# A change to a kernel

A Trainium2 kernel in raw Bass. Each change is traced through the code before it is run; then its result is given, and at the end why.

## The inputs

From the reference program:

~~~python
D_MODEL = 1024
BATCH = 1
SEQ = 512
DEPTH = 2
HGRN_HEADS = 4
HGRN_DIM = 128
HGRN_WIDTH = HGRN_HEADS * HGRN_DIM
CHUNK = 64
ATTN_HEADS = 8
KV_HEADS = 2
HEAD_DIM = 64
ATTN_WIDTH = ATTN_HEADS * HEAD_DIM
KV_WIDTH = KV_HEADS * HEAD_DIM
GROUP = ATTN_HEADS // KV_HEADS
WINDOW = 128
BLOCK = 128
ROPE_THETA = 500000.0
ROPE_DIM = HEAD_DIM // 4
MIX_WIDTH = HGRN_WIDTH + ATTN_WIDTH
IN_SIZES = (HGRN_WIDTH, HGRN_WIDTH, HGRN_WIDTH, HGRN_WIDTH,
            ATTN_WIDTH, KV_WIDTH, KV_WIDTH)
IN_WIDTH = sum(IN_SIZES)
IN_SPLITS = tuple(int(s) for s in np.cumsum(IN_SIZES)[:-1])
D_FF = 2816
N_MOD = 9
EPS = 1e-6
kernel_name = "hymba_hgrn2_swa_sink_macaron_adaln"
_drawn_inputs = setup_inputs
def setup_inputs(seed: int = 0) -> dict:
    key = jax.random.key(seed)
    ks = jax.random.split(key, 24)
    nrm = lambda k, shape, s: jax.random.normal(k, shape, jnp.float32) * s
    gain = lambda k, shape: 1.0 + nrm(k, shape, 0.05)
    x = nrm(ks[0], (BATCH, SEQ, D_MODEL), 1.0)
    c = nrm(ks[1], (BATCH, D_MODEL), 1.0)
    positions = (jnp.arange(SEQ, dtype=jnp.int32)[None, :]
                 + jax.random.randint(ks[2], (BATCH, 1), 0, 1024, dtype=jnp.int32))
    return {
        "x": x,
        "c": c,
        "positions": positions,
        "ada_w": nrm(ks[3], (DEPTH, D_MODEL, N_MOD * D_MODEL), 0.5 * D_MODEL ** -0.5),
        "ada_b": nrm(ks[4], (DEPTH, N_MOD * D_MODEL), 0.02),
        "norm_ffn1": gain(ks[5], (DEPTH, D_MODEL)),
        "ffn1_w_gate": nrm(ks[6], (DEPTH, D_MODEL, D_FF), D_MODEL ** -0.5),
        "ffn1_w_up": nrm(ks[7], (DEPTH, D_MODEL, D_FF), D_MODEL ** -0.5),
        "ffn1_w_down": nrm(ks[8], (DEPTH, D_FF, D_MODEL), D_FF ** -0.5),
        "norm_mix": gain(ks[9], (DEPTH, D_MODEL)),
        "w_in": nrm(ks[10], (DEPTH, D_MODEL, IN_WIDTH), D_MODEL ** -0.5),
        "lb_logits": nrm(ks[11], (DEPTH, HGRN_WIDTH), 1.0),
        "hgrn_norm": gain(ks[12], (DEPTH, HGRN_DIM)),
        "q_norm": gain(ks[13], (DEPTH, HEAD_DIM)),
        "k_norm": gain(ks[14], (DEPTH, HEAD_DIM)),
        "sinks": nrm(ks[15], (DEPTH, ATTN_HEADS), 1.0),
        "w_out": nrm(ks[16], (DEPTH, MIX_WIDTH, D_MODEL), MIX_WIDTH ** -0.5),
        "norm_ffn2": gain(ks[17], (DEPTH, D_MODEL)),
        "ffn2_w_gate": nrm(ks[18], (DEPTH, D_MODEL, D_FF), D_MODEL ** -0.5),
        "ffn2_w_up": nrm(ks[19], (DEPTH, D_MODEL, D_FF), D_MODEL ** -0.5),
        "ffn2_w_down": nrm(ks[20], (DEPTH, D_FF, D_MODEL), D_FF ** -0.5),
    }
def setup_inputs(seed=0):
    import zlib
    import numpy as np
    out = dict(_drawn_inputs(seed))
    spreads = {}
    factors = {'norm_ffn1': 4.685,
     'hgrn_norm': 5.781,
     'q_norm': 8.0,
     'k_norm': 8.0,
     'sinks': 200.0,
     'norm_ffn2': 5.28}
    for name, (base, spread) in spreads.items():
        noise = np.random.default_rng([zlib.crc32(name.encode()), seed]).standard_normal(out[name].shape)
        drawn = base * np.exp(spread * noise) if base else spread * noise
        out[name] = __import__('jax').numpy.asarray(drawn.astype(out[name].dtype))
    for name, factor in factors.items():
        out[name] = (out[name] * factor).astype(out[name].dtype)
    return out
~~~

## The kernel

This version passes the check below. Parts that the changes do not touch are left out, as marked.

~~~python
from contextlib import ExitStack
import numpy as np
import concourse.bass as bass
from concourse import mybir
ALU = mybir.AluOpType
ACT = mybir.ActivationFunctionType
F32 = mybir.dt.float32
F32R = mybir.dt.float32r
I32 = mybir.dt.int32
AX_X = mybir.AxisListType.X
P = 128
DEPTH = 2
D = 1024
T = 512
KD = D // P
NT = T // P
F = 2816
FT = F // P
HH, HD = 4, 128
AH, KVH, AD = 8, 2, 64
QK = AH + KVH
ROPE_HALF = AD // 8
ROPE_THETA = 500000.0
N_MOD = 9
EPS = 1e-6
IN_TILES = 22
LEVELS = 7
NEG = -1e30
TWO_PI = float(2 * np.pi)
TWO_PI_PARTS = (6.28125, 4058 / 2.0 ** 21, 3.0199159795074593e-07)
PI_BELOW = 3.1415925
MAGIC = 1.5 * 2.0 ** 23
GU = 2 * FT
DN = 2 * KD
HALF = FT // 2
P_GU1, P_DN1 = 0, GU
P_IN = P_DN1 + DN
P_OUT = P_IN + IN_TILES
P_GU2 = P_OUT + KD
P_DN2 = P_GU2 + GU
PANELS = P_DN2 + DN
WIDE = HALF * P
C_ADAB, C_NORM = 0, N_MOD * KD
C_LB = C_NORM + 3 * KD
C_HNORM = C_LB + HH
C_C = C_HNORM + 1
N_COLS = C_C + KD
ADA_STEPS, ADA_RING = 16, 4
ADA_EARLY = 2
ADA_MID = N_MOD - ADA_EARLY
IN_ORDER = [4, 5, 6, 7, 0, 1, 2, 3, 8, 9, 10, 11, 12, 13, 14, 15, 16, 17, 18, 19, 20, 21]
K_F, K_Q, K_V, K_G, K_AQ, K_AK, K_AV = "f", "q", "v", "g", "aq", "ak", "av"
KINDS = [K_Q] * 4 + [K_F] * 4 + [K_V] * 4 + [K_G] * 4 + [K_AQ] * 4 + [K_AK, K_AV]
TURNED = (K_V, K_AQ, K_AK, K_AV)
TURN_OF = {}
# ... lines 56 to 58 left out
TURNS = len(TURN_OF)
MIX_STEPS = []
# ... lines 61 to 74 left out
K_IDENT, K_AMASK, K_INVF, K_ONE, K_PER_D, K_PER_H, K_EPS = 0, 128, 384, 392, 393, 394, 395
K_COLS = 396
# ... lines 77 to 87 left out
def trunk_kernel(nc, a, out):
    ctx = ExitStack()
    with ctx:
        place = [16512]
        def sb(name, shape, dt=F32, at=None):
            n = int(np.prod(shape[1:])) * 4
            off = place[0] if at is None else at
            if at is None:
                place[0] += (n + 31) // 32 * 32
            return nc.alloc_sbuf_tensor_at(name, shape, dt, offset=off)
        UNIT = T * 4
# ... lines 99 to 104 left out
        ada_at = place[0]
        ada_raw = sb("ada_raw", [P, ADA_RING, T])
        ada_acc = sb("ada_acc", [P, D])
        region = place[0]
# ... lines 109 to 120 left out
        const = sb("const", [P, K_COLS])
        lmask = sb("lmask", [P, LEVELS, P], I32)
        qkw = sb("qkw", [P, QK, AD])
        cols = sb("cols", [P, DEPTH, N_COLS])
        lower = sb("lower", [P, DEPTH, HH])
        one_minus_lower = sb("one_minus_lower", [P, DEPTH, HH])
        mod = sb("mod", [P, N_MOD, KD])
        scale_col = sb("scale_col", [P, KD])
        gate_col = sb("gate_col", [P, KD])
        cact = sb("cact", [P, KD])
# ... lines 131 to 138 left out
        assert place[0] <= 229344, place[0]
        def unit(name, shape, first):
            return sb(name, shape, F32, at=region + first * UNIT)
        x_rows = unit("x_rows", [P, NT, D], 0)
        col_rows = unit("col_rows", [P, DEPTH, P], 8)
        rope_tmp = unit("rope_tmp", [P, 4, NT, ROPE_HALF], 9)
        pos_i = sb("pos_i", [P, NT], I32, at=region + 10 * UNIT)
        pos_f = unit("pos_f", [P, NT], 11)
        lb_tmp = unit("lb_tmp", [P, 4 + DEPTH, HH], 12)
        q_t = unit("q_t", [P, HH, T], 0)
        f_t = unit("f_t", [P, HH, T], 4)
        k_t = unit("k_t", [P, HH, T], 8)
# ... lines 151 to 168 left out
        bank = [ctx.enter_context(nc.psum_tensor(f"bank{i}", [P, T], F32)) for i in range(8)]
# ... lines 170 to 173 left out
        one = const[:, K_ONE:K_ONE + 1]
        def sem(name):
            return ctx.enter_context(nc.semaphore(name))
# ... lines 177 to 180 left out
        setup_act = sem("setup_act")
        angles = sem("angles")
        raw_in = [sem("raw_in0"), sem("raw_in1")]
        hi_ready = sem("hi_ready")
        lo_ready = sem("lo_ready")
        panel_used = sem("panel_used")
        ada_in = [sem(f"ada_in{i}") for i in range(ADA_RING)]
        ada_step = sem("ada_step")
        ada_cols = sem("ada_cols")
        mod_ready = sem("mod_ready")
# ... lines 191 to 194 left out
        setup_x = sem("setup_x")
        x_done = sem("x_done")
# ... lines 197 to 204 left out
        hf_done = sem("hf_done")
# ... lines 206 to 235 left out
        score_read = sem("score_read")
# ... lines 237 to 244 left out
        passed = sem("passed")
# ... lines 246 to 250 left out
        STARTS = [(lo_ready, 2), (panel_used, 2), (ada_step, ADA_RING), (silu_done, 2), (hid_done, 2), (x_done, 2),
                  (sum_done, 2), (h_lo_done, 2), (in_read, 2), (turn_done, 2), (turn_read, 2), (att_read, 2),
                  (asq_read, 1), (score_read, 2), (rot_done, 1)]
        def X(l, stage, d):
            return KD + l * 3 * KD + stage * KD + d
        def V(l, v):
            return ADA_EARLY + l * N_MOD + v
        N_SETUP = 2 + DEPTH * 7 + 3
        UNITS = HH * (LEVELS + 1)
        STEPS = 47
        w_gu = {P_GU1: (a["ffn1_w_gate"], a["ffn1_w_up"]), P_GU2: (a["ffn2_w_gate"], a["ffn2_w_up"])}
# ... lines 262 to 264 left out
        def _(sp):
            def load_in(dst, src):
                sp.dma_start(dst, src).then_inc(setup_in, 16)
            load_in(const[:], a["const"])
            load_in(lmask[:], a["lmask"].rearrange("p (v t) -> p v t", v=LEVELS))
            for l in range(DEPTH):
                for at, src, n in ((C_ADAB, a["ada_b"], N_MOD * KD), (C_NORM, a["norm_ffn1"], KD),
                                   (C_NORM + KD, a["norm_mix"], KD), (C_NORM + 2 * KD, a["norm_ffn2"], KD),
                                   (C_LB, a["lb_logits"], HH), (C_HNORM, a["hgrn_norm"], 1)):
                    load_in(col_rows[at:at + n, l, :], src[l].rearrange("(r p) -> r p", p=P))
                load_in(col_rows[C_C:C_C + KD, l, :], a["c"][0].rearrange("(r p) -> r p", p=P))
            sp.dma_start(pos_i[:], a["positions"][0].rearrange("(n p) -> p n", p=P), allow_slow_non_contiguous=True)\
              .then_inc(setup_in, 16)
            load_in(x_rows[:], a["x"][0].rearrange("(n p) d -> p n d", p=P))
            load_in(sinks[:].rearrange("p l h -> p (l h)"),
                    a["sinks"].rearrange("(o l) h -> o (l h)", o=1).to_broadcast([P, DEPTH * AH]))
            def load_panel(l, n, kind, i, slot):
                sp.wait_ge(lo_ready, l * PANELS + n + 1)
                if kind in w_gu:
                    src = w_gu[kind][slot % 2][bass.ds(l, 1), :, bass.ds(i * P, P)]
                    k = KD
                elif kind in w_dn:
                    d, half = i
                    src = w_dn[kind][bass.ds(l, 1), half * HALF * P:(half + 1) * HALF * P, bass.ds(d * P, P)]
                    k = HALF
                else:
                    src = (a["w_in"] if kind == P_IN else a["w_out"])[bass.ds(l, 1), :, bass.ds(i * P, P)]
                    k = KD
                dst = raw[:, slot % 2, 0:k * P].rearrange("p (k c) -> p k c", c=P)
                sp.dma_start(dst, src.rearrange("a (k p) c -> p (a k) c", p=P)).then_inc(raw_in[slot % 2], 16)
            def load_ada(layer, vec, v, s):
                half, k = s // KD, s % KD
                sp.wait_ge(ada_step, v * ADA_STEPS + s + 1)
                src = a["ada_w"][bass.ds(layer, 1), k * P:(k + 1) * P, bass.ds(vec * D + half * T, T)]
                sp.dma_start(ada_raw[:, s % ADA_RING, :], src.rearrange("a p c -> p (a c)"))\
                  .then_inc(ada_in[s % ADA_RING], 16)
            for v in range(ADA_EARLY):
                for s in range(ADA_STEPS):
                    load_ada(0, v, v, s)
            def gate_up_loads(l, base, i, ada=None):
                for q in range(4):
                    if ada is not None:
                        layer, vec, v = ada
                        for s in range(4 * q, 4 * q + 4):
                            load_ada(layer, vec, v, s)
                    load_panel(l, base + 4 * i + q, base, 2 * i + q // 2, q)
            with sp.Fori(0, DEPTH) as l:
                sp.wait_ge(rot_done, l + 1)
                sp.dma_start(qkw[:, 0:AH, :], a["q_norm"][bass.ds(l, 1)].unsqueeze(1).to_broadcast([P, AH, AD]))\
                  .then_inc(row_in, 16)
                sp.dma_start(qkw[:, AH:QK, :], a["k_norm"][bass.ds(l, 1)].unsqueeze(1).to_broadcast([P, KVH, AD]))\
                  .then_inc(row_in, 16)
                for base, n_ada, first in ((P_GU1, ADA_MID, True), (P_GU2, ADA_EARLY, False)):
                    if not first:
                        for i in range(IN_TILES):
                            load_panel(l, P_IN + i, P_IN, IN_ORDER[i], i)
                        with sp.Fori(0, KD // 2) as i:
                            for q in range(2):
                                load_panel(l, P_OUT + 2 * i + q, P_OUT, 2 * i + q, q)
                    gate_up_loads(l, base, 0)
                    if not first:
                        sp.wait_ge(score_read, (l + 1) * 4 * NT + 2)
                        sp.sem_inc(passed, 1)
                    with sp.Fori(0, n_ada) as i:
                        if first:
                            gate_up_loads(l, base, i + 1, (l, i + ADA_EARLY, V(l, i)))
                        else:
                            gate_up_loads(l, base, i + 1, (DEPTH - 1, i, V(l, i + ADA_MID)))
                    with sp.Fori(n_ada + 1, FT // 2) as i:
                        gate_up_loads(l, base, i)
                    with sp.Fori(0, KD // 2) as i:
                        for q in range(4):
                            load_panel(l, base + GU + 4 * i + q, base + GU, (2 * i + q // 2, q % 2), q)
            sp.wait_ge(out_sb, KD)
            sp.dma_start(out[0].rearrange("(n p) d -> p n d", p=P), x_rows[:]).then_inc(stored, 16)
            sp.wait_ge(stored, 16)
        @block.scalar
        def _(act):
# ... lines 343 to 348 left out
            def square_tile(l, stage, d, slot):
                act.wait_ge(x_done, X(l, stage, d) + 3)
                act.wait_ge(sum_done, X(l, stage, d) + 1)
                nc.scalar.activation(sq[:, slot % 2, :], x[:, bass.ds(d, 1), :].rearrange("p a t -> p (a t)"), ACT.Square)\
                    .then_inc(sq_done, 1)
            act.wait_ge(setup_cols, DEPTH)
            nc.scalar.activation(cact[:], cols[:, 0, C_C:C_C + KD], ACT.Silu).then_inc(setup_act, 1)
            for d in range(KD):
                square_tile(0, -1, d, d)
            act.wait_ge(angles, 1)
            nc.scalar.activation(lb_tmp[:, 4:4 + DEPTH], lb_tmp[:, 4:4 + DEPTH], ACT.Exp).then_inc(setup_act, 1)
            act.wait_ge(angles, 2)
            nc.scalar.activation(sin_t[:], rope_tmp[:, 0], ACT.Sin).then_inc(setup_act, 1)
            nc.scalar.activation(cos_t[:], rope_tmp[:, 0], ACT.Sin, scale=0.5).then_inc(setup_act, 1)
            def norm(l, n):
                vec = (0, 3, 6)[n]
                act.wait_ge(ms_done, l * 3 + n + 1)
                nc.scalar.activation(root[:], bank[6][:, 0:NT], ACT.Sqrt, bias=eps).then_inc(root_done, 1)
                act.wait_ge(inv_done, l * 3 + n + 1)
                for k in range(KD):
                    at = l * (3 * KD) + n * KD + k
                    act.wait_ge(xn_done, at + 1)
                    act.wait_ge(h_lo_done, at + 1)
                    nc.scalar.activation(hidf[:, k % 2, :], sil[:, k % 2, :], ACT.Identity,
                                         bias=mod[:, vec, k:k + 1], scale=scale_col[:, k:k + 1]).then_inc(hf_done, 1)
                    act.wait_ge(hf_done, at + 1)
                    nc.scalar.activation(h_hi[:, k, :], hidf[:, k % 2, :], ACT.Copy).then_inc(h_hi_done, 1)
            def silu_tile(l, ffn, f, slot):
                at = l * (2 * FT) + ffn * FT + f
                act.wait_ge(panel_used, l * PANELS + (P_GU1, P_GU2)[ffn] + 2 * f + 3)
                act.wait_ge(hid_done, at + 1)
                nc.scalar.activation(sil[:, slot, :], bank[2 * slot][:], ACT.Silu).then_inc(silu_done, 1)
            def hidden_hi(l, ffn, f, slot):
# ... lines 382 to 384 left out
            def gate_up(l, ffn, i, last=False):
                base = (P_GU1, P_GU2)[ffn]
                for q in range(4):
                    split_hi(l, base + 4 * i + q + 2, HALF if last and q >= 2 else KD, q)
                    if q % 2 == 0:
                        silu_tile(l, ffn, 2 * i + q // 2, q // 2)
                    else:
                        hidden_hi(l, ffn, 2 * i + q // 2, q // 2)
            def down(l, ffn, i, after):
                base = (P_DN1, P_DN2)[ffn]
                for q in range(4):
                    if q < 2 or after:
                        split_hi(l, base + 4 * i + q + 2, HALF if q < 2 else after, q)
                    if q % 2:
                        square_tile(l, 2 * ffn, 2 * i + q // 2, q // 2)
            def ffn_phase(l, ffn):
                norm(l, 2 * ffn)
                with act.Fori(0, FT // 2 - 1) as i:
                    gate_up(l, ffn, i)
                gate_up(l, ffn, FT // 2 - 1, last=True)
                with act.Fori(0, KD // 2 - 1) as i:
                    down(l, ffn, i, HALF)
                down(l, ffn, KD // 2 - 1, (KD, 0)[ffn])
# ... lines 408 to 435 left out
                def hroot(_):
                    act.wait_ge(oms_done, (l + 1) * HH)
                    nc.scalar.activation(o_root[:], bank[7][:, 0:HH * NT], ACT.Sqrt, bias=eps).then_inc(oroot_done, 1)
# ... lines 439 to 490 left out
        def _(pe):
            def product(dst, wslot, k, act_hi, act_lo, k0=0, first=True, last=True, ready=None):
                for kt in range(k):
                    hi = w_hi[:, wslot, kt * P:(kt + 1) * P]
                    lo = w_lo[:, wslot, kt * P:(kt + 1) * P]
                    if ready is not None:
                        ready(kt)
                    nc.tensor.matmul(dst, hi, act_hi[:, k0 + kt, :], start=first and kt == 0, stop=False)
                    nc.tensor.matmul(dst, hi, act_lo[:, k0 + kt, :], start=False, stop=False)
                    mm = nc.tensor.matmul(dst, lo, act_hi[:, k0 + kt, :], start=False, stop=last and kt == k - 1)
                mm.then_inc(panel_used, 1)
                return mm
            pe.wait_ge(setup_in, N_SETUP * 16)
            for l in range(DEPTH):
                nc.tensor.transpose(bank[l][:, 0:N_COLS], col_rows[0:N_COLS, l, :], ident[0:N_COLS, 0:N_COLS])\
                    .then_inc(setup_pe, 1)
            for d in range(KD):
                pe.wait_ge(x_done, d + 1)
                for n in range(NT):
                    mm = nc.tensor.transpose(bank[4 + d % 2][:, n * P:(n + 1) * P], x_rows[:, n, d * P:(d + 1) * P], ident)
                mm.then_inc(setup_x, 1)
            def ada_columns(v):
                pe.wait_ge(ada_step, v * ADA_STEPS + ADA_STEPS + ADA_RING)
                for m in range(KD):
                    mm = nc.tensor.matmul(bank[7][:, m:m + 1], ada_acc[:, m * P:(m + 1) * P], one, start=True, stop=True)
                mm.then_inc(ada_cols, 1)
            for v in range(ADA_EARLY):
                ada_columns(v)
            def norm(l, n):
                pe.wait_ge(sum_done, X(l, n - 1, 0) + KD + 2)
                for c in range(NT):
                    mm = nc.tensor.matmul(bank[6][:, c:c + 1], ssum[:, c * P:(c + 1) * P], per_d, start=True, stop=True)
                mm.then_inc(ms_done, 1)
                pe.wait_ge(inv_done, l * 3 + n + 1)
                for c in range(NT):
                    mm = nc.tensor.matmul(bank[6][:, c * P:(c + 1) * P], inv[:, c:c + 1].to_broadcast([P, P]), ident,
                                          start=True, stop=True)
                mm.then_inc(rstd_done, 1)
            def gate_up(l, ffn, i, ada=None):
                base = (P_GU1, P_GU2)[ffn]
                for q in range(4):
                    f = 2 * i + q // 2
                    if ada is not None and q == 3:
                        ada_columns(ada)
                    pe.wait_ge(lo_ready, l * PANELS + base + 4 * i + q + 3)
                    pe.wait_ge(hid_done if q % 2 else silu_done, l * (2 * FT) + ffn * FT + f + 1)
                    ready = (lambda kt: pe.wait_ge(h_lo_done, l * (3 * KD) + 2 * ffn * KD + kt + 3)) if q == 0 else None
                    product(bank[q][:], q % 2, KD, h_hi, h_lo, ready=ready)
            def down(l, ffn, i, first):
                base = (P_DN1, P_DN2)[ffn]
                for q in range(4):
                    d = 2 * i + q // 2
                    pe.wait_ge(lo_ready, l * PANELS + base + 4 * i + q + 3)
                    if q % 2 == 0:
                        pe.wait_ge(x_done, X(l, 2 * ffn, d) + 1)
                    ready = None
                    if first and q < 2:
                        def ready(kt, q=q):
                            pe.wait_ge(hid_lo_done, l * (2 * FT) + ffn * FT + q * HALF + kt + 1)
                    product(bank[4 + q // 2][:], q % 2, HALF, hid_hi, hid_lo, k0=(q % 2) * HALF, first=q % 2 == 0,
                            last=q % 2 == 1, ready=ready)
            def ffn_phase(l, ffn):
                norm(l, 2 * ffn)
                n_ada = (ADA_MID, ADA_EARLY)[ffn]
                with pe.Fori(0, n_ada) as i:
                    gate_up(l, ffn, i, V(l, i + (0, ADA_MID)[ffn]))
                with pe.Fori(n_ada, FT // 2) as i:
                    gate_up(l, ffn, i)
                down(l, ffn, 0, True)
                with pe.Fori(1, KD // 2) as i:
                    down(l, ffn, i, False)
# ... lines 562 to 587 left out
                def level(v):
                    pe.wait_ge(kq_ready, l * (LEVELS + 2) + v + 1)
                    units(HH * (v + 1), lambda h: kq[:, v % 2, h, :], lambda h: kq[:, v % 2, h, :])
# ... lines 591 to 706 left out
        def _(dve):
# ... lines 708 to 710 left out
            def add_squares(l, stage, d, slot):
                at = X(l, stage, d)
                dve.wait_ge(sq_done, at + 1)
                dve.wait_ge(sum_done, at + 2)
                tt(ssum[:], ssum[:], sq[:, slot, :], ALU.add).then_inc(sum_done, 1)
            done = [0]
            def link(ins):
                done[0] += 1
                ins.then_inc(setup_step, 1)
                dve.wait_ge(setup_step, done[0])
            nc.vector.memset(ssum[:], 0.0).then_inc(sum_zero, 1)
            dve.wait_ge(sum_zero, 1)
            dve.wait_ge(setup_in, N_SETUP * 16)
            for l in range(DEPTH):
                dve.wait_ge(setup_pe, l + 1)
                nc.vector.tensor_copy(cols[:, l, :], bank[l][:, 0:N_COLS]).then_inc(setup_cols, 1)
            for d in range(KD):
                dve.wait_ge(setup_x, d + 1)
                nc.vector.tensor_copy(x[:, d, :], bank[4 + d % 2][:]).then_inc(x_done, 1)
                if d:
                    add_squares(0, -1, d - 1, (d - 1) % 2)
            add_squares(0, -1, KD - 1, (KD - 1) % 2)
            dve.wait_ge(setup_cols, DEPTH)
            logit = lambda l: cols[:, l, C_LB:C_LB + HH]
            top, total, run = lb_tmp[:, 0], lb_tmp[:, 1], lb_tmp[:, 2]
# ... lines 736 to 757 left out
            for c in TWO_PI_PARTS:
                link(stt(ang, turns_, -c, ang, ALU.mult, ALU.add))
            ts(ang, ang, PI_BELOW, -PI_BELOW, ALU.min, ALU.max).then_inc(angles, 1)
            dve.wait_ge(setup_act, 4)
            link(tt(part, cos_t[:], cos_t[:], ALU.mult))
            link(ts(cos_t[:], part, -2.0, 1.0, ALU.mult, ALU.add))
            def ada_piece(v, s):
                half, k = s // KD, s % KD
                dve.wait_ge(ada_in[s % ADA_RING], v * (ADA_STEPS // ADA_RING * 16) + (s // ADA_RING + 1) * 16)
                acc = ada_acc[:, half * T:(half + 1) * T]
                if k == 0:
                    ins = ts(acc, ada_raw[:, s % ADA_RING, :], cact[:, k:k + 1], None, ALU.mult)
                else:
                    dve.wait_ge(ada_step, v * ADA_STEPS + s + ADA_RING)
                    ins = stt(acc, ada_raw[:, s % ADA_RING, :], cact[:, k:k + 1], acc, ALU.mult, ALU.add)
                ins.then_inc(ada_step, 1)
            def ada_store(layer, vec, v):
                dve.wait_ge(ada_cols, v + 1)
                tt(mod[:, bass.ds(vec, 1), :].rearrange("p a k -> p (a k)"), bank[7][:, 0:KD],
                   cols[:, bass.ds(layer, 1), bass.ds(vec * KD, KD)].rearrange("p a k -> p (a k)"), ALU.add)\
                    .then_inc(mod_ready, 1)
            dve.wait_ge(setup_act, 1)
            for v in range(ADA_EARLY):
                for s in range(ADA_STEPS):
                    ada_piece(v, s)
                ada_store(0, v, v)
            def split_lo(l, n, k, slot):
                dve.wait_ge(hi_ready, l * PANELS + n + 1)
                tt(w_lo[:, slot % 2, 0:k * P], raw[:, slot % 2, 0:k * P], w_hi[:, slot % 2, 0:k * P], ALU.subtract)\
                    .then_inc(lo_ready, 1)
            def norm(l, n):
                dve.wait_ge(mod_ready, V(l, 0 if n == 0 else ADA_MID))
                dve.wait_ge(root_done, l * 3 + n + 1)
                stt(scale_col[:], mod[:, 3 * n + 1, :], 1.0,
                    cols[:, bass.ds(l, 1), C_NORM + n * KD:C_NORM + (n + 1) * KD].rearrange("p a k -> p (a k)"),
                    ALU.add, ALU.mult)
                nc.vector.reciprocal(inv[:], root[:]).then_inc(inv_done, 1)
                nc.vector.memset(ssum[:], 0.0).then_inc(sum_zero, 1)
                dve.wait_ge(rstd_done, l * 3 + n + 1)
                def low(k):
                    dve.wait_ge(h_hi_done, l * (3 * KD) + n * KD + k + 1)
                    tt(h_lo[:, k, :], hidf[:, k % 2, :], h_hi[:, k, :], ALU.subtract).then_inc(h_lo_done, 1)
                for k in range(KD):
                    tt(sil[:, k % 2, :], bank[6][:], x[:, k, :], ALU.mult).then_inc(xn_done, 1)
                    if k:
                        low(k - 1)
                low(KD - 1)
            def gate_column(l, stage):
                dve.wait_ge(mod_ready, V(l, 1 if stage == 0 else ADA_MID))
                ts(gate_col[:], mod[:, 3 * stage + 2, :], 1.0 if stage == 1 else 0.5, None, ALU.mult)\
                    .then_inc(gate_col_done, 1)
                dve.wait_ge(gate_col_done, l * 3 + stage + 1)
                dve.sem_inc(passed, 1)
            def update_x(l, stage, d, slot, panels):
                dve.wait_ge(panel_used, panels + 2)
                xd = x[:, bass.ds(d, 1), :].rearrange("p a t -> p (a t)")
                stt(xd, bank[4 + slot][:], gate_col[:, bass.ds(d, 1)], xd, ALU.mult, ALU.add).then_inc(x_done, 1)
            def hidden(l, ffn, f, slot):
                dve.wait_ge(panel_used, l * PANELS + (P_GU1, P_GU2)[ffn] + 2 * f + 4)
                dve.wait_ge(silu_done, l * (2 * FT) + ffn * FT + f + 3)
                tt(hidf[:, slot, :], bank[2 * slot + 1][:], sil[:, slot, :], ALU.mult).then_inc(hid_done, 1)
            def hidden_lo(l, ffn, f, slot):
                dve.wait_ge(hid_hi_done, l * (2 * FT) + ffn * FT + f + 1)
                at = (slice(None), bass.ds(f, 1), slice(None))
                tt(hid_lo[at].rearrange("p a t -> p (a t)"), hidf[:, slot, :], hid_hi[at].rearrange("p a t -> p (a t)"),
                   ALU.subtract).then_inc(hid_lo_done, 1)
            ADA_SHARE = ((0, 4), (4, 10), (10, 16), (16, 16))
            def gate_up(l, ffn, i, last=False, ada=None):
                base = (P_GU1, P_GU2)[ffn]
                for q in range(4):
                    f, slot = 2 * i + q // 2, q // 2
                    if q == 3 and ada is not None:
                        ada_store(*ada)
                    if q % 2:
                        hidden(l, ffn, f, slot)
                    split_lo(l, base + 4 * i + q + 2, HALF if last and q >= 2 else KD, q)
                    if q % 2:
                        hidden_lo(l, ffn, f, slot)
                    if ada is not None:
                        for s in range(*ADA_SHARE[q]):
                            ada_piece(ada[2], s)
            def down(l, ffn, i, after):
                base = (P_DN1, P_DN2)[ffn]
                for q in range(4):
                    d = 2 * i + q // 2
                    if q % 2:
                        update_x(l, 2 * ffn, d, q // 2, l * PANELS + base + 4 * i + q + 1)
                    if q < 2 or after:
                        split_lo(l, base + 4 * i + q + 2, HALF if q < 2 else after, q)
                    if q % 2:
                        add_squares(l, 2 * ffn, d, q // 2)
            def ffn_phase(l, ffn):
                norm(l, 2 * ffn)
                n_ada = (ADA_MID, ADA_EARLY)[ffn]
                with dve.Fori(0, n_ada) as i:
                    if ffn == 0:
                        gate_up(l, ffn, i, ada=(l, i + ADA_EARLY, V(l, i)))
                    else:
                        gate_up(l, ffn, i, ada=(DEPTH - 1, i, V(l, i + ADA_MID)))
                with dve.Fori(n_ada, FT // 2 - 1) as i:
                    gate_up(l, ffn, i)
                gate_up(l, ffn, FT // 2 - 1, last=True)
                gate_column(l, 2 * ffn)
                with dve.Fori(0, KD // 2 - 1) as i:
                    down(l, ffn, i, HALF)
                down(l, ffn, KD // 2 - 1, (KD, 0)[ffn])
# ... lines 864 to 869 left out
                def chunks(ap):
                    return ap.rearrange("p (c t) -> p c t", t=P)
# ... lines 872 to 903 left out
                def halves(ap, v):
                    return ap.rearrange("p h (b w s) -> p (h b) w s", w=2, s=1 << v)
# ... lines 906 to 1021 left out
INPUTS = ["x", "c", "positions", "ada_w", "ada_b", "norm_ffn1", "ffn1_w_gate", "ffn1_w_up", "ffn1_w_down", "norm_mix",
          "w_in", "lb_logits", "hgrn_norm", "q_norm", "k_norm", "sinks", "w_out", "norm_ffn2", "ffn2_w_gate",
          "ffn2_w_up", "ffn2_w_down"]
def kernel(**inputs):
# ... lines 1026 to 1030 left out
    aps = {name: nc.dram_tensor(name, v.shape, mybir.dt.from_np(v.dtype), kind="ExternalInput").ap()
           for name, v in arrays.items()}
    out = nc.dram_tensor("out", (1, T, D), F32, kind="ExternalOutput").ap()
# ... lines 1034 to 1036 left out
~~~

## The check

Each version is built for the chip and then run in the instruction-level simulator with its race detector on. The run must end, and the outputs must be finite and agree with the reference within bounds. A version can fail by a data race, a semaphore race, a deadlock, NaN or inf, wrong values, a read of memory that it has not written, or a refusal by the build. The simulator fills memory that was never written with NaN and refuses most reads of bytes that still belong to an earlier tile.

## Change 1, to the kernel above

~~~diff
--- before.py
+++ after.py
@@ -45,9 +45,13 @@
 C_HNORM = C_LB + HH
 C_C = C_HNORM + 1
 N_COLS = C_C + KD
-ADA_STEPS, ADA_RING = 16, 4
+ADA_RING = 4
+ADA_HALVES1, ADA_WHOLE, ADA_HALVES2 = 6, 4, 4
+ADA_UNITS = ADA_HALVES1 + ADA_WHOLE + ADA_HALVES2
+ADA_PIECES = KD * (ADA_HALVES1 + 2 * ADA_WHOLE + ADA_HALVES2)
 ADA_EARLY = 2
-ADA_MID = N_MOD - ADA_EARLY
+ADA_SHARE_HALF = ((0, 3), (3, 6), (6, 8), (8, 8))
+ADA_SHARE_WHOLE = ((0, 5), (5, 10), (10, 16), (16, 16))
 IN_ORDER = [4, 5, 6, 7, 0, 1, 2, 3, 8, 9, 10, 11, 12, 13, 14, 15, 16, 17, 18, 19, 20, 21]
 K_F, K_Q, K_V, K_G, K_AQ, K_AK, K_AV = "f", "q", "v", "g", "aq", "ak", "av"
 KINDS = [K_Q] * 4 + [K_F] * 4 + [K_V] * 4 + [K_G] * 4 + [K_AQ] * 4 + [K_AK, K_AV]
@@ -124,7 +128,7 @@
         cols = sb("cols", [P, DEPTH, N_COLS])
         lower = sb("lower", [P, DEPTH, HH])
         one_minus_lower = sb("one_minus_lower", [P, DEPTH, HH])
-        mod = sb("mod", [P, N_MOD, KD])
+        mod = sb("mod", [P, N_MOD * KD])
         scale_col = sb("scale_col", [P, KD])
         gate_col = sb("gate_col", [P, KD])
         cact = sb("cact", [P, KD])
@@ -144,7 +148,9 @@
         rope_tmp = unit("rope_tmp", [P, 4, NT, ROPE_HALF], 9)
         pos_i = sb("pos_i", [P, NT], I32, at=region + 10 * UNIT)
         pos_f = unit("pos_f", [P, NT], 11)
-        lb_tmp = unit("lb_tmp", [P, 4 + DEPTH, HH], 12)
+        lb_tmp = sb("lb_tmp", [P, 4 + DEPTH, HH], F32, at=region + 11 * UNIT + 64)
+        ada_first = unit("ada_first", [P, KD, 2 * D], 12)
+        ada_sum = sb("ada_sum", [P, 2 * D], F32, at=ada_at)
         q_t = unit("q_t", [P, HH, T], 0)
         f_t = unit("f_t", [P, HH, T], 4)
         k_t = unit("k_t", [P, HH, T], 8)
@@ -184,6 +190,10 @@
         hi_ready = sem("hi_ready")
         lo_ready = sem("lo_ready")
         panel_used = sem("panel_used")
+        x_in = sem("x_in")
+        lmask_in = sem("lmask_in")
+        first_in = [sem(f"first_in{k}") for k in range(KD)]
+        first_step = sem("first_step")
         ada_in = [sem(f"ada_in{i}") for i in range(ADA_RING)]
         ada_step = sem("ada_step")
         ada_cols = sem("ada_cols")
@@ -253,9 +263,18 @@
                   (asq_read, 1), (score_read, 2), (rot_done, 1)]
         def X(l, stage, d):
             return KD + l * 3 * KD + stage * KD + d
-        def V(l, v):
-            return ADA_EARLY + l * N_MOD + v
-        N_SETUP = 2 + DEPTH * 7 + 3
+        def A(l, u):
+            phase, i = u
+            return (l * ADA_UNITS + (0, ADA_HALVES1, ADA_HALVES1 + ADA_WHOLE)[phase] + i,
+                    l * ADA_PIECES + (0, KD * ADA_HALVES1, KD * (ADA_HALVES1 + 2 * ADA_WHOLE))[phase]
+                    + i * (KD, 2 * KD, KD)[phase],
+                    (1, 2, 1)[phase],
+                    (ADA_EARLY * KD, ADA_EARLY * KD + ADA_HALVES1 * KD // 2, 0)[phase] + i * (KD // 2, KD, KD // 2)[phase])
+        def AL(l, phase):
+            return DEPTH - 1 if phase == 2 else l
+        def M(l, u):
+            return l * ADA_UNITS + u + 1
+        N_SETUP = 1 + DEPTH * 7 + 2
         UNITS = HH * (LEVELS + 1)
         STEPS = 47
         w_gu = {P_GU1: (a["ffn1_w_gate"], a["ffn1_w_up"]), P_GU2: (a["ffn2_w_gate"], a["ffn2_w_up"])}
@@ -265,19 +284,21 @@
         def _(sp):
             def load_in(dst, src):
                 sp.dma_start(dst, src).then_inc(setup_in, 16)
-            load_in(const[:], a["const"])
-            load_in(lmask[:], a["lmask"].rearrange("p (v t) -> p v t", v=LEVELS))
             for l in range(DEPTH):
+                load_in(col_rows[C_C:C_C + KD, l, :], a["c"][0].rearrange("(r p) -> r p", p=P))
                 for at, src, n in ((C_ADAB, a["ada_b"], N_MOD * KD), (C_NORM, a["norm_ffn1"], KD),
                                    (C_NORM + KD, a["norm_mix"], KD), (C_NORM + 2 * KD, a["norm_ffn2"], KD),
                                    (C_LB, a["lb_logits"], HH), (C_HNORM, a["hgrn_norm"], 1)):
                     load_in(col_rows[at:at + n, l, :], src[l].rearrange("(r p) -> r p", p=P))
-                load_in(col_rows[C_C:C_C + KD, l, :], a["c"][0].rearrange("(r p) -> r p", p=P))
+            load_in(const[:], a["const"])
             sp.dma_start(pos_i[:], a["positions"][0].rearrange("(n p) -> p n", p=P), allow_slow_non_contiguous=True)\
               .then_inc(setup_in, 16)
-            load_in(x_rows[:], a["x"][0].rearrange("(n p) d -> p n d", p=P))
             load_in(sinks[:].rearrange("p l h -> p (l h)"),
                     a["sinks"].rearrange("(o l) h -> o (l h)", o=1).to_broadcast([P, DEPTH * AH]))
+            sp.dma_start(x_rows[:], a["x"][0].rearrange("(n p) d -> p n d", p=P)).then_inc(x_in, 16)
+            for k in range(KD):
+                sp.dma_start(ada_first[:, k, :], a["ada_w"][0, k * P:(k + 1) * P, 0:2 * D]).then_inc(first_in[k], 16)
+            sp.dma_start(lmask[:], a["lmask"].rearrange("p (v t) -> p v t", v=LEVELS)).then_inc(lmask_in, 16)
             def load_panel(l, n, kind, i, slot):
                 sp.wait_ge(lo_ready, l * PANELS + n + 1)
                 if kind in w_gu:
@@ -292,49 +313,62 @@
                     k = KD
                 dst = raw[:, slot % 2, 0:k * P].rearrange("p (k c) -> p k c", c=P)
                 sp.dma_start(dst, src.rearrange("a (k p) c -> p (a k) c", p=P)).then_inc(raw_in[slot % 2], 16)
-            def load_ada(layer, vec, v, s):
-                half, k = s // KD, s % KD
-                sp.wait_ge(ada_step, v * ADA_STEPS + s + 1)
-                src = a["ada_w"][bass.ds(layer, 1), k * P:(k + 1) * P, bass.ds(vec * D + half * T, T)]
+            def load_ada(l, u, s):
+                _, piece, _, col = A(l, u)
+                sp.wait_ge(ada_step, piece + s + 1)
+                src = a["ada_w"][bass.ds(AL(l, u[0]), 1), s % KD * P:(s % KD + 1) * P, bass.ds(col * P + s // KD * T, T)]
                 sp.dma_start(ada_raw[:, s % ADA_RING, :], src.rearrange("a p c -> p (a c)"))\
                   .then_inc(ada_in[s % ADA_RING], 16)
-            for v in range(ADA_EARLY):
-                for s in range(ADA_STEPS):
-                    load_ada(0, v, v, s)
-            def gate_up_loads(l, base, i, ada=None):
+            def gate_up_loads(l, ffn, i, ada=None, last=False):
+                base = (P_GU1, P_GU2)[ffn]
                 for q in range(4):
+                    if last and q >= 2:
+                        load_panel(l, base + GU + q - 2, base + GU, (0, q % 2), q)
+                    else:
+                        load_panel(l, base + 4 * i + q + 2, base, 2 * i + (q + 2) // 2, q)
                     if ada is not None:
-                        layer, vec, v = ada
-                        for s in range(4 * q, 4 * q + 4):
-                            load_ada(layer, vec, v, s)
-                    load_panel(l, base + 4 * i + q, base, 2 * i + q // 2, q)
+                        for s in range(*ADA_SHARE_HALF[q]):
+                            load_ada(l, ada, s)
+            def down_loads(l, ffn, i, last=False):
+                base = (P_DN1, P_DN2)[ffn]
+                for q in range(4):
+                    if last and q >= 2:
+                        if ffn == 0:
+                            load_panel(l, P_IN + q - 2, P_IN, IN_ORDER[q - 2], q)
+                    else:
+                        load_panel(l, base + 4 * i + q + 2, base, (2 * i + (q + 2) // 2, q % 2), q)
+                    if ffn == 0:
+                        for s in range(*ADA_SHARE_WHOLE[q]):
+                            load_ada(l, (1, i), s)
+            def ffn_loads(l, ffn):
+                phase, n_ada = ((0, ADA_HALVES1), (2, ADA_HALVES2))[ffn]
+                with sp.Fori(0, n_ada) as i:
+                    gate_up_loads(l, ffn, i, (phase, i))
+                with sp.Fori(n_ada, FT // 2 - 1) as i:
+                    gate_up_loads(l, ffn, i)
+                gate_up_loads(l, ffn, FT // 2 - 1, last=True)
+                with sp.Fori(0, KD // 2 - 1) as i:
+                    down_loads(l, ffn, i)
+                down_loads(l, ffn, KD // 2 - 1, last=True)
             with sp.Fori(0, DEPTH) as l:
                 sp.wait_ge(rot_done, l + 1)
                 sp.dma_start(qkw[:, 0:AH, :], a["q_norm"][bass.ds(l, 1)].unsqueeze(1).to_broadcast([P, AH, AD]))\
                   .then_inc(row_in, 16)
                 sp.dma_start(qkw[:, AH:QK, :], a["k_norm"][bass.ds(l, 1)].unsqueeze(1).to_broadcast([P, KVH, AD]))\
                   .then_inc(row_in, 16)
-                for base, n_ada, first in ((P_GU1, ADA_MID, True), (P_GU2, ADA_EARLY, False)):
-                    if not first:
-                        for i in range(IN_TILES):
-                            load_panel(l, P_IN + i, P_IN, IN_ORDER[i], i)
-                        with sp.Fori(0, KD // 2) as i:
-                            for q in range(2):
-                                load_panel(l, P_OUT + 2 * i + q, P_OUT, 2 * i + q, q)
-                    gate_up_loads(l, base, 0)
-                    if not first:
-                        sp.wait_ge(score_read, (l + 1) * 4 * NT + 2)
-                        sp.sem_inc(passed, 1)
-                    with sp.Fori(0, n_ada) as i:
-                        if first:
-                            gate_up_loads(l, base, i + 1, (l, i + ADA_EARLY, V(l, i)))
-                        else:
-                            gate_up_loads(l, base, i + 1, (DEPTH - 1, i, V(l, i + ADA_MID)))
-                    with sp.Fori(n_ada + 1, FT // 2) as i:
-                        gate_up_loads(l, base, i)
-                    with sp.Fori(0, KD // 2) as i:
-                        for q in range(4):
-                            load_panel(l, base + GU + 4 * i + q, base + GU, (2 * i + q // 2, q % 2), q)
+                for q in range(2):
+                    load_panel(l, P_GU1 + q, P_GU1, 0, q)
+                ffn_loads(l, 0)
+                for i in range(2, IN_TILES):
+                    load_panel(l, P_IN + i, P_IN, IN_ORDER[i], i)
+                with sp.Fori(0, KD // 2) as i:
+                    for q in range(2):
+                        load_panel(l, P_OUT + 2 * i + q, P_OUT, 2 * i + q, q)
+                for q in range(2):
+                    load_panel(l, P_GU2 + q, P_GU2, 0, q)
+                sp.wait_ge(score_read, (l + 1) * 4 * NT + 2)
+                sp.sem_inc(passed, 1)
+                ffn_loads(l, 1)
             sp.wait_ge(out_sb, KD)
             sp.dma_start(out[0].rearrange("(n p) d -> p n d", p=P), x_rows[:]).then_inc(stored, 16)
             sp.wait_ge(stored, 16)
@@ -370,7 +404,7 @@
                     act.wait_ge(xn_done, at + 1)
                     act.wait_ge(h_lo_done, at + 1)
                     nc.scalar.activation(hidf[:, k % 2, :], sil[:, k % 2, :], ACT.Identity,
-                                         bias=mod[:, vec, k:k + 1], scale=scale_col[:, k:k + 1]).then_inc(hf_done, 1)
+                                         bias=mod[:, vec * KD + k:vec * KD + k + 1], scale=scale_col[:, k:k + 1]).then_inc(hf_done, 1)
                     act.wait_ge(hf_done, at + 1)
                     nc.scalar.activation(h_hi[:, k, :], hidf[:, k % 2, :], ACT.Copy).then_inc(h_hi_done, 1)
             def silu_tile(l, ffn, f, slot):
@@ -504,18 +538,22 @@
             for l in range(DEPTH):
                 nc.tensor.transpose(bank[l][:, 0:N_COLS], col_rows[0:N_COLS, l, :], ident[0:N_COLS, 0:N_COLS])\
                     .then_inc(setup_pe, 1)
+            pe.wait_ge(x_in, 16)
             for d in range(KD):
                 pe.wait_ge(x_done, d + 1)
                 for n in range(NT):
                     mm = nc.tensor.transpose(bank[4 + d % 2][:, n * P:(n + 1) * P], x_rows[:, n, d * P:(d + 1) * P], ident)
                 mm.then_inc(setup_x, 1)
-            def ada_columns(v):
-                pe.wait_ge(ada_step, v * ADA_STEPS + ADA_STEPS + ADA_RING)
-                for m in range(KD):
+            pe.wait_ge(first_step, KD)
+            for m in range(2 * KD):
+                mm = nc.tensor.matmul(bank[7][:, m:m + 1], ada_sum[:, m * P:(m + 1) * P], one, start=True, stop=True)
+            mm.then_inc(ada_cols, 1)
+            def ada_columns(l, u):
+                _, piece, halves, _ = A(l, u)
+                pe.wait_ge(ada_step, piece + halves * KD + ADA_RING)
+                for m in range(halves * KD // 2):
                     mm = nc.tensor.matmul(bank[7][:, m:m + 1], ada_acc[:, m * P:(m + 1) * P], one, start=True, stop=True)
                 mm.then_inc(ada_cols, 1)
-            for v in range(ADA_EARLY):
-                ada_columns(v)
             def norm(l, n):
                 pe.wait_ge(sum_done, X(l, n - 1, 0) + KD + 2)
                 for c in range(NT):
@@ -530,12 +568,12 @@
                 base = (P_GU1, P_GU2)[ffn]
                 for q in range(4):
                     f = 2 * i + q // 2
-                    if ada is not None and q == 3:
-                        ada_columns(ada)
                     pe.wait_ge(lo_ready, l * PANELS + base + 4 * i + q + 3)
                     pe.wait_ge(hid_done if q % 2 else silu_done, l * (2 * FT) + ffn * FT + f + 1)
                     ready = (lambda kt: pe.wait_ge(h_lo_done, l * (3 * KD) + 2 * ffn * KD + kt + 3)) if q == 0 else None
                     product(bank[q][:], q % 2, KD, h_hi, h_lo, ready=ready)
+                if ada is not None:
+                    ada_columns(l, ada)
             def down(l, ffn, i, first):
                 base = (P_DN1, P_DN2)[ffn]
                 for q in range(4):
@@ -549,11 +587,13 @@
                             pe.wait_ge(hid_lo_done, l * (2 * FT) + ffn * FT + q * HALF + kt + 1)
                     product(bank[4 + q // 2][:], q % 2, HALF, hid_hi, hid_lo, k0=(q % 2) * HALF, first=q % 2 == 0,
                             last=q % 2 == 1, ready=ready)
+                if ffn == 0:
+                    ada_columns(l, (1, i))
             def ffn_phase(l, ffn):
                 norm(l, 2 * ffn)
-                n_ada = (ADA_MID, ADA_EARLY)[ffn]
+                phase, n_ada = ((0, ADA_HALVES1), (2, ADA_HALVES2))[ffn]
                 with pe.Fori(0, n_ada) as i:
-                    gate_up(l, ffn, i, V(l, i + (0, ADA_MID)[ffn]))
+                    gate_up(l, ffn, i, (phase, i))
                 with pe.Fori(n_ada, FT // 2) as i:
                     gate_up(l, ffn, i)
                 down(l, ffn, 0, True)
@@ -724,12 +764,6 @@
             for l in range(DEPTH):
                 dve.wait_ge(setup_pe, l + 1)
                 nc.vector.tensor_copy(cols[:, l, :], bank[l][:, 0:N_COLS]).then_inc(setup_cols, 1)
-            for d in range(KD):
-                dve.wait_ge(setup_x, d + 1)
-                nc.vector.tensor_copy(x[:, d, :], bank[4 + d % 2][:]).then_inc(x_done, 1)
-                if d:
-                    add_squares(0, -1, d - 1, (d - 1) % 2)
-            add_squares(0, -1, KD - 1, (KD - 1) % 2)
             dve.wait_ge(setup_cols, DEPTH)
             logit = lambda l: cols[:, l, C_LB:C_LB + HH]
             top, total, run = lb_tmp[:, 0], lb_tmp[:, 1], lb_tmp[:, 2]
@@ -761,34 +795,50 @@
             dve.wait_ge(setup_act, 4)
             link(tt(part, cos_t[:], cos_t[:], ALU.mult))
             link(ts(cos_t[:], part, -2.0, 1.0, ALU.mult, ALU.add))
-            def ada_piece(v, s):
+            for d in range(KD):
+                dve.wait_ge(setup_x, d + 1)
+                nc.vector.tensor_copy(x[:, d, :], bank[4 + d % 2][:]).then_inc(x_done, 1)
+                if d:
+                    add_squares(0, -1, d - 1, (d - 1) % 2)
+            add_squares(0, -1, KD - 1, (KD - 1) % 2)
+            dve.wait_ge(setup_act, 1)
+            for k in range(KD):
+                dve.wait_ge(first_in[k], 16)
+                if k == 0:
+                    ins = ts(ada_sum[:], ada_first[:, k, :], cact[:, k:k + 1], None, ALU.mult)
+                else:
+                    dve.wait_ge(first_step, k)
+                    ins = stt(ada_sum[:], ada_first[:, k, :], cact[:, k:k + 1], ada_sum[:], ALU.mult, ALU.add)
+                ins.then_inc(first_step, 1)
+            dve.wait_ge(ada_cols, 1)
+            tt(mod[:, 0:2 * KD], bank[7][:, 0:2 * KD], cols[:, 0, 0:2 * KD], ALU.add).then_inc(mod_ready, 1)
+            dve.wait_ge(lmask_in, 16)
+            def ada_piece(l, u, s):
+                _, piece, _, _ = A(l, u)
                 half, k = s // KD, s % KD
-                dve.wait_ge(ada_in[s % ADA_RING], v * (ADA_STEPS // ADA_RING * 16) + (s // ADA_RING + 1) * 16)
+                dve.wait_ge(ada_in[s % ADA_RING], piece * (16 // ADA_RING) + (s // ADA_RING + 1) * 16)
                 acc = ada_acc[:, half * T:(half + 1) * T]
                 if k == 0:
                     ins = ts(acc, ada_raw[:, s % ADA_RING, :], cact[:, k:k + 1], None, ALU.mult)
                 else:
-                    dve.wait_ge(ada_step, v * ADA_STEPS + s + ADA_RING)
+                    dve.wait_ge(ada_step, piece + s + ADA_RING)
                     ins = stt(acc, ada_raw[:, s % ADA_RING, :], cact[:, k:k + 1], acc, ALU.mult, ALU.add)
                 ins.then_inc(ada_step, 1)
-            def ada_store(layer, vec, v):
-                dve.wait_ge(ada_cols, v + 1)
-                tt(mod[:, bass.ds(vec, 1), :].rearrange("p a k -> p (a k)"), bank[7][:, 0:KD],
-                   cols[:, bass.ds(layer, 1), bass.ds(vec * KD, KD)].rearrange("p a k -> p (a k)"), ALU.add)\
+            def ada_store(l, u):
+                number, _, halves, col = A(l, u)
+                n = halves * KD // 2
+                dve.wait_ge(ada_cols, number + 2)
+                tt(mod[:, bass.ds(col, n)], bank[7][:, 0:n],
+                   cols[:, bass.ds(AL(l, u[0]), 1), bass.ds(col, n)].rearrange("p a k -> p (a k)"), ALU.add)\
                     .then_inc(mod_ready, 1)
-            dve.wait_ge(setup_act, 1)
-            for v in range(ADA_EARLY):
-                for s in range(ADA_STEPS):
-                    ada_piece(v, s)
-                ada_store(0, v, v)
             def split_lo(l, n, k, slot):
                 dve.wait_ge(hi_ready, l * PANELS + n + 1)
                 tt(w_lo[:, slot % 2, 0:k * P], raw[:, slot % 2, 0:k * P], w_hi[:, slot % 2, 0:k * P], ALU.subtract)\
                     .then_inc(lo_ready, 1)
             def norm(l, n):
-                dve.wait_ge(mod_ready, V(l, 0 if n == 0 else ADA_MID))
+                dve.wait_ge(mod_ready, M(l, (0, ADA_HALVES1, ADA_HALVES1 + ADA_WHOLE)[n]))
                 dve.wait_ge(root_done, l * 3 + n + 1)
-                stt(scale_col[:], mod[:, 3 * n + 1, :], 1.0,
+                stt(scale_col[:], mod[:, (3 * n + 1) * KD:(3 * n + 2) * KD], 1.0,
                     cols[:, bass.ds(l, 1), C_NORM + n * KD:C_NORM + (n + 1) * KD].rearrange("p a k -> p (a k)"),
                     ALU.add, ALU.mult)
                 nc.vector.reciprocal(inv[:], root[:]).then_inc(inv_done, 1)
@@ -803,8 +853,8 @@
                         low(k - 1)
                 low(KD - 1)
             def gate_column(l, stage):
-                dve.wait_ge(mod_ready, V(l, 1 if stage == 0 else ADA_MID))
-                ts(gate_col[:], mod[:, 3 * stage + 2, :], 1.0 if stage == 1 else 0.5, None, ALU.mult)\
+                dve.wait_ge(mod_ready, M(l, (2, ADA_HALVES1 + 1, ADA_HALVES1 + ADA_WHOLE)[stage]))
+                ts(gate_col[:], mod[:, (3 * stage + 2) * KD:(3 * stage + 3) * KD], 1.0 if stage == 1 else 0.5, None, ALU.mult)\
                     .then_inc(gate_col_done, 1)
                 dve.wait_ge(gate_col_done, l * 3 + stage + 1)
                 dve.sem_inc(passed, 1)
@@ -821,21 +871,20 @@
                 at = (slice(None), bass.ds(f, 1), slice(None))
                 tt(hid_lo[at].rearrange("p a t -> p (a t)"), hidf[:, slot, :], hid_hi[at].rearrange("p a t -> p (a t)"),
                    ALU.subtract).then_inc(hid_lo_done, 1)
-            ADA_SHARE = ((0, 4), (4, 10), (10, 16), (16, 16))
             def gate_up(l, ffn, i, last=False, ada=None):
                 base = (P_GU1, P_GU2)[ffn]
                 for q in range(4):
                     f, slot = 2 * i + q // 2, q // 2
-                    if q == 3 and ada is not None:
-                        ada_store(*ada)
                     if q % 2:
                         hidden(l, ffn, f, slot)
                     split_lo(l, base + 4 * i + q + 2, HALF if last and q >= 2 else KD, q)
                     if q % 2:
                         hidden_lo(l, ffn, f, slot)
                     if ada is not None:
-                        for s in range(*ADA_SHARE[q]):
-                            ada_piece(ada[2], s)
+                        for s in range(*ADA_SHARE_HALF[q]):
+                            ada_piece(l, ada, s)
+                if ada is not None:
+                    ada_store(l, ada)
             def down(l, ffn, i, after):
                 base = (P_DN1, P_DN2)[ffn]
                 for q in range(4):
@@ -846,14 +895,16 @@
                         split_lo(l, base + 4 * i + q + 2, HALF if q < 2 else after, q)
                     if q % 2:
                         add_squares(l, 2 * ffn, d, q // 2)
+                    if ffn == 0:
+                        for s in range(*ADA_SHARE_WHOLE[q]):
+                            ada_piece(l, (1, i), s)
+                if ffn == 0:
+                    ada_store(l, (1, i))
             def ffn_phase(l, ffn):
                 norm(l, 2 * ffn)
-                n_ada = (ADA_MID, ADA_EARLY)[ffn]
+                phase, n_ada = ((0, ADA_HALVES1), (2, ADA_HALVES2))[ffn]
                 with dve.Fori(0, n_ada) as i:
-                    if ffn == 0:
-                        gate_up(l, ffn, i, ada=(l, i + ADA_EARLY, V(l, i)))
-                    else:
-                        gate_up(l, ffn, i, ada=(DEPTH - 1, i, V(l, i + ADA_MID)))
+                    gate_up(l, ffn, i, ada=(phase, i))
                 with dve.Fori(n_ada, FT // 2 - 1) as i:
                     gate_up(l, ffn, i)
                 gate_up(l, ffn, FT // 2 - 1, last=True)
~~~

### Trace

1. The hunks in order.
- Constants: `ADA_STEPS`, `ADA_MID` go; units of 6 halves, 4 wholes, 4 halves per layer, and two share tables arrive.
- `mod` becomes flat `[P, 72]`.
- `lb_tmp` moves to unit 11 + 64 bytes; `ada_first` goes at unit 12, `ada_sum` at `ada_at`.
- New semaphores `x_in`, `lmask_in`, `first_in[k]`, `first_step`.
- `V` gives way to `A`, `AL`, `M`; `N_SETUP` is rewritten.
- SP: the setup loads are reordered, and panel loads now run two ahead with ada loads in gate/up and down.
- ACT: one edit, the index of `mod` in `norm`.
- PE: `x_in` wait, 16 early columns from `ada_sum`, `ada_columns` at the end of `gate_up` and of `down` for ffn 0.
- DVE: the x copy loop moves from before the lower-bound and angle work to after `link(ts(cos_t[:], part, ...))`; the early ada sums, `ada_piece`, `ada_store`, `norm`, `gate_column`, `gate_up`, `down` follow the new numbering.

2. Setup count. `setup_in` gets 7 loads for each of 2 layers, then const, `pos_i` and sinks: 17. `N_SETUP = 1 + DEPTH * 7 + 2` is 17. x and lmask have their own semaphores. Closed.

3. Space and overlap. A unit is 2048 bytes. `pos_f` uses 16 bytes of unit 11 and `lb_tmp` 96 bytes from offset 64, so they are disjoint. `ada_first` is 8*2048*4 = 65536 bytes, units 12 to 43. The layout of the region beyond is in left-out lines, so no finding rests on it. `ada_sum` is 8192 bytes, exactly `ada_raw`. The question is whether an SP ada load could overwrite it early, since `ada_step` starts at 4 and the first wait is for 1. The load follows `load_panel` for panel 2, which waits for `lo_ready` 3. That start value is 2, so one `split_lo` must finish. `split_lo` is defined after `dve.wait_ge(ada_cols, 1)`, so every call follows the PE read of `ada_sum`. Closed by that wait.

4. Ada numbering. Phase 0 pieces run from 0 to 47, phase 1 from 48 to 111, phase 2 from 112 to 143, and `ADA_PIECES` is 8*(6+8+4) = 144. Columns run 16 to 39, 40 to 71, and 0 to 15. For phase 1, i = 3, col is 64 and n is 8, ending at 72. A piece offset of 48 gives 48*4 = 192 on each ring semaphore, which is 12 loads of 16. `ada_cols` for unit 0 is awaited at 2: the early group plus this one. `M(0,2)` is 3, which covers the early store and two half units, all of vector 2. `M(0,6)` is 7, which covers vectors 3 and 4. `M(0,7)` covers vector 5, and `M(0,10)` the rest. These agree.

5. Panel loads. Gate/up i = 0 loads panels 2 to 5 with indices 1, 1, 2, 2; i = 9 loads 38 to 41; the last loads 42 and 43, then down panels 0 and 1. Down i = 0 loads 2 to 5, i = 2 loads 10 to 13, and i = 3 loads 14, 15 and, for ffn 0, `P_IN` 0 and 1. The later loop starts at 2. Slots keep their parity. Closed.

6. Ada loads against panels, a possible cycle. In down at q = 0, SP loads its panel, then s = 0 to 4. The load s = 4 waits for `ada_step` at piece + 5, which with the start of 4 means piece 0 of the unit. DVE reaches piece 0 after `split_lo` for the panel that SP loaded first. At q = 1, s = 9 waits for piece 5, whose load precedes it. PE issues product q = 3 before `ada_columns`, and DVE asks for that product in `hidden` or `update_x` before `ada_store`. No cycle there.

7. The moved x loop and the waits that go with it. DVE now runs, in this order:
`dve.wait_ge(setup_act, 4)`
the two `link` instructions on `cos_t`,
then `nc.vector.tensor_copy(x[:, d, :], bank[4 + d % 2][:]).then_inc(x_done, 1)`.
Who raises `setup_act` to 4? The printed increments are all on ACT: the Silu on `cact` (1), the Exp on `lb_tmp` (2), the Sin into `sin_t` (3), the Sin into `cos_t` (4).

8. ACT order, unchanged by the diff, since its only ACT hunk is in `norm`. After the Silu comes
`for d in range(KD): square_tile(0, -1, d, d)`
and only then `act.wait_ge(angles, 1)` and the Exp.
`square_tile` begins with `act.wait_ge(x_done, X(l, stage, d) + 3)`. For l = 0, stage = -1, d = 0, `X` is 8 + 0 - 8 + 0 = 0, so the wait is for 3. `STARTS` gives `(x_done, 2)`, so one real increment is needed.

9. Can anything else supply it? `x_done` is raised by the DVE copy above and by `update_x`, which lies in `down`, after the whole DVE setup. Any mixer increment in left-out lines would also belong to later layer work, which needs the normalised x. The PE setup only reads `x_done`: d = 0 waits for 1 and d = 1 for 2, so two transpose groups run, and d = 2 waits for 3. PE raises `setup_x`, not `x_done`. `setup_act` is likewise raised only by the four ACT instructions.

10. Running it by hand. DVE copies `cols`, `setup_cols` reaches 2, and ACT does the Silu, so `setup_act` is 1. ACT stops at `x_done >= 3` with the value at 2. DVE proceeds into the lower-bound and angle work, partly left out. It cannot get past the printed `dve.wait_ge(setup_act, 4)`, whether or not a left-out line stops it earlier. `setup_act` stays at 1, because Exp and both Sins stand behind the square loop in ACT's in-order stream; the Trainium skill's page on PSUM gives the ScalarE and VectorE queues as strict FIFO. The copy that would raise `x_done` to 3 stands behind that DVE wait. In the earlier order the copies preceded the angle work, so `square_tile` could finish; that order has been removed.

11. Remaining places. The lmask wait on DVE and the `score_read` wait on SP lie after the stop and cannot release it. SP gets its setup DMAs away and then waits on panel progress from DVE.

12. Weighing. The numbering, panel order and `ada_sum` reuse hold where printed. The cycle of step 10 is certain on every schedule: ACT waits for the first x copy, and DVE waits for ACT's Sin before making it. It comes in setup, before any layer work. The forecast is a deadlock.

Verdict before the run: it deadlocks (chance of passing: 2 in 100).

### Result

The version deadlocked.

~~~text
DeadlockException: Deadlock detected!
simulate(): machine quiescent with 52 timeline(s) still parked — deadlock:
  core 0 I-1261: parked on SemWait { wait: SyncWait { sync_type: semaphore, id: 134, ant_name: Some("x_done"), wait_mode: sem_ge_imm, wait_value: Some(3), wait_reg: None }, receive_overhead_ns: 4 }
  core 0 I-2624: parked on SemWait { wait: SyncWait { sync_type: semaphore, id: 134, ant_name: Some("x_done"), wait_mode: sem_ge_imm, wait_value: Some(3), wait_reg: None }, receive_overhead_ns: 29 }
~~~

## Trying a fix

Steps 7 to 10 found this fault. The message's `x_done` waits for 3 fit `square_tile(0, -1, 0, 0)` on ACT and d = 2 of the PE transposes; it names no engine. The repair puts ACT's squares after both Sins, matching DVE's new order.

~~~diff
--- before.py
+++ after.py
@@ -388,6 +388,4 @@
             act.wait_ge(setup_cols, DEPTH)
             nc.scalar.activation(cact[:], cols[:, 0, C_C:C_C + KD], ACT.Silu).then_inc(setup_act, 1)
-            for d in range(KD):
-                square_tile(0, -1, d, d)
             act.wait_ge(angles, 1)
             nc.scalar.activation(lb_tmp[:, 4:4 + DEPTH], lb_tmp[:, 4:4 + DEPTH], ACT.Exp).then_inc(setup_act, 1)
@@ -395,4 +393,6 @@
             nc.scalar.activation(sin_t[:], rope_tmp[:, 0], ACT.Sin).then_inc(setup_act, 1)
             nc.scalar.activation(cos_t[:], rope_tmp[:, 0], ACT.Sin, scale=0.5).then_inc(setup_act, 1)
+            for d in range(KD):
+                square_tile(0, -1, d, d)
             def norm(l, n):
                 vec = (0, 3, 6)[n]
~~~

ACT now raises `setup_act` to 4 with no x copy, so DVE reaches the copies. Copy d then feeds square d, and `add_squares` for d frees the slot for square d + 2; no count changes. The risk is what the deadlock hid: `ada_first` over left-out buffers from unit 12 on, and the early panel loads and splits near it. The printed waits agree, so passing is likely. Chance of passing: 82 in 100.

The patched version passed the check.

The run confirms that with the squares behind both Sins the setup completes and the outputs agree; the patched version was not run on a chip. The patch cures the fault and gives up no overlap: each square needs an x copy, and DVE makes those copies only after `setup_act` reaches 4. The forecast's worry about buffers beyond unit 12 was a guess at left-out lines. The printed lines show no second place to mend.

## Why change 1 failed

The deciding rule comes from the code: a wait cannot be met by an increment that itself depends on a later instruction of the waiting engine. Before the change, DVE copied x ahead of the angle work, so the squares could finish without anything from ACT's Exp or Sins. A chip would hang too, since each engine's wait blocks its own stream; not run.

The trace in hindsight. Steps 7 to 10 decided it, and they hold. Step 9 guessed that left-out mixer code raises `x_done` only in later work, and step 10 left open where DVE first stops; neither alters the cycle, and the message does not settle DVE's stopping point. Step 3 left the region layout beyond `ada_first` open; the patched version's pass supports it in the simulator only. The panel and ada numbering of steps 4 to 6 lies past the stop, so the failure did not test it, but the patched version keeps it unchanged and passes.

To carry over. When a block that raises a semaphore is moved past a wait on another engine, list what that other engine must do before satisfying the wait, and check whether any of it waits for the moved block, counting the semaphore's starting value.
